# A change to a kernel

A Trainium2 kernel in Tile for eight cores. Each change is traced through the code before it is run; then its result is given, and at the end why.

## The inputs

From the reference program:

~~~python
D_MODEL = 1024
BATCH = 1
SEQ = 1024
DEPTH = 1
SB_HEADS = 8
SB_HEAD_DIM = 64
SB_WIDTH = SB_HEADS * SB_HEAD_DIM
SB_BLOCK = 128
GLA_HEADS = 4
GLA_DK = 64
GLA_DV = 128
GLA_KW = GLA_HEADS * GLA_DK
GLA_VW = GLA_HEADS * GLA_DV
GLA_RANK = 16
GLA_TAU = 16.0
GLA_CHUNK = 64
D_FF = 2816
CONV_WIDTH = 3
EPS = 1e-6
IN_SIZES = (SB_WIDTH, SB_WIDTH, SB_WIDTH,
            GLA_KW, GLA_KW, GLA_VW, GLA_VW,
            GLA_RANK,
            D_MODEL, D_MODEL)
IN_TOTAL = sum(IN_SIZES)
kernel_name = "hybrid_stickbreak_gla_convffn"
_drawn_inputs = setup_float32
def setup_float32(seed: int = 0) -> dict:
    key = jax.random.key(0)
    ks = jax.random.split(key, 16)
    f32 = jnp.float32
    def nrm(k, shape, scale):
        return jax.random.normal(k, shape, f32) * scale
    return {
        "x": jax.random.normal(ks[0], (BATCH, SEQ, D_MODEL), f32),
        "norm_mix_g": 1.0 + nrm(ks[1], (DEPTH, D_MODEL), 0.02),
        "w_in": nrm(ks[2], (DEPTH, D_MODEL, IN_TOTAL), D_MODEL ** -0.5),
        "b_gate": nrm(ks[3], (DEPTH, 2, D_MODEL), 0.02),
        "w_alpha_up": nrm(ks[4], (DEPTH, GLA_RANK, GLA_KW), GLA_RANK ** -0.5),
        "b_alpha": nrm(ks[5], (DEPTH, GLA_KW), 0.1),
        "gla_norm_g": 1.0 + nrm(ks[6], (DEPTH, GLA_VW), 0.02),
        "w_branch_sb": nrm(ks[7], (DEPTH, SB_WIDTH, D_MODEL), SB_WIDTH ** -0.5),
        "w_branch_gla": nrm(ks[8], (DEPTH, GLA_VW, D_MODEL), GLA_VW ** -0.5),
        "w_out": nrm(ks[9], (DEPTH, D_MODEL, D_MODEL), D_MODEL ** -0.5),
        "norm_ffn_g": 1.0 + nrm(ks[10], (DEPTH, D_MODEL), 0.02),
        "w_ffn_in": nrm(ks[11], (DEPTH, D_MODEL, 2 * D_FF), D_MODEL ** -0.5),
        "conv_w": nrm(ks[12], (DEPTH, CONV_WIDTH, D_FF), CONV_WIDTH ** -0.5),
        "conv_b": nrm(ks[13], (DEPTH, D_FF), 0.01),
        "w_ffn_out": nrm(ks[14], (DEPTH, D_FF, D_MODEL), D_FF ** -0.5),
        "norm_final_g": 1.0 + nrm(ks[15], (D_MODEL,), 0.02),
    }
def setup_float32(seed=0):
    import zlib
    import numpy as np
    out = dict(_drawn_inputs(seed))
    spreads = {}
    factors = {'norm_mix_g': 3.195,
     'b_gate': 8.0,
     'b_alpha': 3.611,
     'gla_norm_g': 8.0,
     'norm_ffn_g': 11.425,
     'conv_b': 31.669,
     'norm_final_g': 8.188}
    for name, (base, spread) in spreads.items():
        noise = np.random.default_rng([zlib.crc32(name.encode()), seed]).standard_normal(out[name].shape)
        drawn = base * np.exp(spread * noise) if base else spread * noise
        out[name] = __import__('jax').numpy.asarray(drawn.astype(out[name].dtype))
    for name, factor in factors.items():
        out[name] = (out[name] * factor).astype(out[name].dtype)
    return out
def setup_inputs():
    return {k: jnp.asarray(v).astype(jnp.bfloat16) for k, v in setup_float32(0).items()}
~~~

## The kernel

This version passes the check below.

~~~python
import numpy as np
import ml_dtypes
from concourse import bass, mybir
from concourse.libnrt import PhysicalAddress, get_dma_mask_from_physical, logical_to_physical_core_id
BF = mybir.dt.bfloat16
F16 = mybir.dt.float16
F32 = mybir.dt.float32
I32 = mybir.dt.int32
U16 = mybir.dt.uint16
ACTF = mybir.ActivationFunctionType
ALU = mybir.AluOpType
PSUM = bass.MemoryType.PSUM
P = 128
D = 1024
H = 512
EPS = 1e-6
CORES8 = ("core_a", "core_b", "hbm")
GROUPS = [list(range(8))]
FF = 352
JW = (128, 128, 96)
NEG = -30000.0
KP = (0, 1, 4, 5, 2, 3, 6, 7)
def input_shard_spec():
    return {
        "w_alpha_up": (None, None, ("core_a", "core_b")),
        "b_alpha": (None, ("core_a", "core_b")),
        "conv_w": (None, None, CORES8),
        "conv_b": (None, CORES8),
        "gla_norm_g": (None, CORES8),
    }
def _consts():
    s = np.arange(P)[:, None]
    t = np.arange(P)[None, :]
    t6 = np.arange(64)[None, :]
    same = (s // 64) == (t // 64)
    bf = np.concatenate(
        [
            (s == t).astype(np.float32),
            np.where(s >= t, NEG, 0.0),
            ((s % 64) <= t6).astype(np.float32),
            np.ones((P, 64), np.float32),
        ],
        axis=1,
    ).astype(ml_dtypes.bfloat16)
    f16 = np.concatenate(
        [
            np.where(s >= t, -1.0, 0.0),
            -np.ones((P, P)),
            np.where((s <= t) & same, -1.0 / 16, 0.0),
            np.where((s > t) & same, -1.0 / 16, 0.0),
        ],
        axis=1,
    ).astype(np.float16)
    f32 = np.concatenate([(s % n) == (t % n) for n in (64, 32)], axis=1).astype(np.float32)
    return bf, f16, f32
def kernel(tc, ins, outs):
    nc = tc.nc
    pe, act, dve, pool, sp = nc.tensor, nc.scalar, nc.vector, nc.gpsimd, nc.sync
    out = outs[0]
    w_in = ins["w_in"]
    bf_np, f16_np, f32_np = _consts()
    cbf_d = nc.inline_tensor(bf_np, name="cbf")
    cf16_d = nc.inline_tensor(f16_np, name="cf16")
    cf32_d = nc.inline_tensor(f32_np, name="cf32")
    def dep(i2, i1, sync):
        kind = mybir.DependencyClass.Sync if sync else mybir.DependencyClass.NoSync
        tc.add_manual_dep(
            i2.ins, i1.ins.name,
            mybir.DependencyInfo(kind, mybir.DependencyReason.DATA),
            reason="order",
        )
    with (
        tc.tile_pool(name="const", bufs=1) as cp,
        tc.tile_pool(name="wts", bufs=1) as wp,
        tc.tile_pool(name="acts", bufs=1) as ap,
        tc.tile_pool(name="work", bufs=1) as kp,
        tc.tile_pool(name="ps", bufs=6, space=PSUM) as pp,
        tc.tile_pool(name="psacc", bufs=1, space=PSUM) as pacc,
    ):
        def bank(dt=F32):
            return pp.tile([P, 512 if dt == F32 else 1024], dt, name="bank", tag="bank")
        def accb():
            return [pacc.tile([P, H], F32, name=f"acc{i}", tag=f"acc{i}") for i in range(2)]
        xnT = [ap.tile([P, 8, 8, 64], BF, name=f"xnT{h}") for h in range(2)]
        rxS = [ap.tile([64, 8, 64], BF, name=f"rxS{h}") for h in range(2)]
        rxG = ap.tile([P, 8, 2, 64], BF, name="rxG")
        gate = [ap.tile([P, 8, 2, 64], F16, name=f"gate{h}") for h in range(2)]
        hnT = xnT
        mR = [[ap.tile([P, 6 if j == 2 else 8, 64], BF, name=f"mR{h}{j}") for j in range(3)] for h in range(2)]
        gat = [t[:].rearrange("p r k t -> p r (k t)") for t in xnT]
        shared = [t[:] for t in (*xnT, *rxS, rxG, *gate, *mR[0], *mR[1])]
        NSEM = 20
        col_cm = tc.collective(replica_groups=GROUPS, shared_outs=shared, sems=NSEM)
        cc = col_cm.__enter__()
        E = mybir.EngineType
        man = tc.manual_schedule(engines={E.PE, E.Activation, E.DVE, E.Pool, E.SP})
        man.__enter__()
        sem_i = [0]
        def bcast(dst, src, full, **kw):
            s = cc.sems[sem_i[0]]
            sem_i[0] += 1
            inc = cc.remote_dma_broadcast_einops(dst, src, remote_sem=s, **kw)
            trig = cc.last_trigger
            cc.wait_inc(s, inc, acquire=[full])
            return trig
        x_t = [ap.tile([P, H], BF, name=f"x_t{h}") for h in range(2)]
        pid = sp.partition_id()
        c64 = sp.snap(pid * 64)
        for h in range(2):
            sp.dma_start(out=x_t[h][:], in_=ins["x"][0, bass.ds(c64 + h * 512, 64), :].rearrange("t (c f) -> c t f", c=2))
        def load_g(eng, src, nm):
            t = cp.tile([P, H], BF, name=nm)
            for ch in range(2):
                eng.dma_start(out=t[ch * 64:ch * 64 + 64, :], in_=src[:, ch * H:ch * H + H].to_broadcast([64, H]))
            return t
        pairm = cp.tile([P, P], F32, name="pairm")
        act.dma_start(out=pairm[:], in_=cf32_d[:, 0:P])
        gmix = load_g(act, ins["norm_mix_g"][0:1, :], "gmix")
        cbf = cp.tile([P, 2 * P + 128], BF, name="cbf_s")
        act.dma_start(out=cbf[:], in_=cbf_d[:, :])
        ident = cbf[:, 0:P]
        mneg = cbf[:, P:2 * P]
        cmask = cbf[:, 2 * P:2 * P + 64]
        onesb = cbf[:, 2 * P + 64:2 * P + 128]
        mhalf = cp.tile([P, 1], F32, name="mhalf")
        pool.memset(mhalf[:], -0.5)
        warm = cp.tile([P, 1], F32, name="warm")
        act.activation(warm[:], mhalf[:], ACTF.Softplus)
        w_a = wp.tile([P, 8, 320], BF, name="w_a", tag="w_a")
        w_sqk = wp.tile([P, 8, 128], BF, name="w_sqk")
        w_ga = wp.tile([P, 8, 16], BF, name="w_ga")
        w_gc = wp.tile([P, 8, 256], BF, name="w_gc")
        w_r = wp.tile([P, 8, 64], BF, name="w_r")
        def wcols(c, n):
            return w_in[0, :, bass.ds(c, n)].rearrange("(k p) c -> p k c", p=P)
        h64 = sp.snap((pid // 2) * 64)
        c128 = sp.snap(pid * 128)
        f352 = sp.snap(pid * FF)
        w_al = cp.tile([16, 64], BF, name="w_al")
        b_al = cp.tile([1, 64], BF, name="b_al")
        sp.dma_start(out=w_ga[:], in_=wcols(3072, 16))
        sp.dma_start(out=w_al[:], in_=ins["w_alpha_up"][0, :, :])
        sp.dma_start(out=b_al[:], in_=ins["b_alpha"][0:1, :])
        sp.dma_start(out=w_sqk[:, :, 0:64], in_=wcols(c64, 64))
        sp.dma_start(out=w_sqk[:, :, 64:128], in_=wcols(c64 + 512, 64))
        sp.dma_start(out=w_a[:, :, 64:128], in_=wcols(c64 + 1024, 64))
        sp.dma_start(out=w_a[:, :, 128:192], in_=wcols(c64 + 2048, 64))
        scr = [wp.tile([P, 8 * D], BF, name=f"scr{i}", tag=f"fo{i + 1}") for i in range(2)]
        scr_at = [0, 0]
        def carve(i, shape, dt):
            size = 4 if dt == F32 else 2
            n = 1
            for v in shape[1:]:
                n *= v
            o = scr_at[i]
            scr_at[i] += n * size // 2
            assert scr_at[i] <= 8 * D
            v = scr[i][0:shape[0], o:o + n * size // 2]
            if dt != BF:
                v = v.bitcast(dt)
            if len(shape) == 3:
                v = v.rearrange("p (a b) -> p a b", b=shape[2])
            return v
        epsb = cp.tile([P, 1], F32, name="epsb")
        pool.memset(epsb[:], EPS / 2)
        par_rows = [slice(0, 64), slice(64, 128)]
        G = slice(64, 128)
        def put_T(dst, tp, q):
            return dve.tensor_copy(
                dst[:, 4 * q:4 * q + 4, :].rearrange("p (c j) t -> p c j t", c=2),
                tp[:, q * 256:q * 256 + 256].rearrange("p (j c t) -> p c j t", j=2, c=2),
            )
        def norm_steps(src, g, dst):
            junk = kp.tile([P, H], BF, name="junk")
            ss = kp.tile([P, 1], F32, name="ss", bufs=2)
            act.activation(junk[:], src, ACTF.Square, accum_out=ss[:])
            yield
            pm = bank()
            pe.matmul(pm[:, 0:1], pairm[:], ss[:], start=True, stop=True)
            a = kp.tile([P, 1], F32, name="ra", bufs=2)
            dve.tensor_scalar(a[:], pm[:, 0:1], 1.0 / D, EPS, ALU.mult, ALU.add)
            r = kp.tile([P, 1], F32, name="rr", bufs=2)
            pool.tensor_tensor(r[:], a[:], mhalf[:, 0:1], ALU.pow)
            yield
            tp = bank(BF)
            s2 = [kp.tile([P, 256], BF, name=f"nrm_s{q}", bufs=2) for q in range(2)]
            for q in range(2):
                cs = slice(q * 256, q * 256 + 256)
                dve.scalar_tensor_tensor(s2[q][:], src[:, cs], r[:], g[:, cs], ALU.mult, ALU.mult)
            for q in range(2):
                for j in range(2):
                    pe.transpose(tp[:, (2 * q + j) * P:(2 * q + j + 1) * P], s2[q][:, j * P:(j + 1) * P], ident)
            yield
            for q in range(2):
                put_T(dst, tp, q)
        def run(g):
            for _ in g:
                pass
        xT = [ap.tile([P, 8, 64], BF, name=f"xT{h}") for h in range(2)]
        sq_j = kp.tile([P, H], BF, name="junk")
        x_ss = [kp.tile([P, 1], F32, name="ss", bufs=2) for _ in range(2)]
        x_pm = [bank() for _ in range(2)]
        x_a = [kp.tile([P, 1], F32, name="ra", bufs=2) for _ in range(2)]
        x_r = [kp.tile([P, 1], F32, name="rr", bufs=2) for _ in range(2)]
        x_s = [[kp.tile([P, 256], BF, name=f"nrm_s{q}", bufs=2) for q in range(2)] for _ in range(2)]
        wb = bank()
        def warm_up(n, cols=384):
            for _ in range(n):
                pe.matmul(wb[:, 0:cols], ident, cbf[:, 0:cols], start=True, stop=True)
        for h in range(2):
            act.activation(sq_j[:], x_t[h][:], ACTF.Square, accum_out=x_ss[h][:])
            pe.matmul(x_pm[h][:, 0:1], pairm[:], x_ss[h][:], start=True, stop=True)
            warm_up(7 - 2 * h, P)
        def x_rstd(h):
            dve.tensor_scalar(x_a[h][:], x_pm[h][:, 0:1], 1.0 / D, EPS, ALU.mult, ALU.add)
            pool.tensor_tensor(x_r[h][:], x_a[h][:], mhalf[:, 0:1], ALU.pow)
        def x_scale(h):
            for q in range(2):
                cs = slice(q * 256, q * 256 + 256)
                dve.scalar_tensor_tensor(x_s[h][q][:], x_t[h][:, cs], x_r[h][:], gmix[:, cs], ALU.mult, ALU.mult)
        def x_trans(h):
            tp = bank(BF)
            for q in range(2):
                for j in range(2):
                    pe.transpose(tp[:, (2 * q + j) * P:(2 * q + j + 1) * P], x_s[h][q][:, j * P:(j + 1) * P], ident)
            return [put_T(xT[h], tp, q) for q in range(2)]
        x_rstd(0)
        x_scale(0)
        x_rstd(1)
        trig_x = []
        gaw = carve(0, [16, 8, P], BF)
        for h in range(2):
            if h:
                x_scale(1)
            xc = x_trans(h)
            if h == 0:
                dep(sp.dma_start(out=w_a[:, :, 192:256], in_=wcols(h64 + 1792, 64)), xc[1], True)
                gap = bank(BF)
                for k in range(8):
                    pe.transpose(gap[0:16, k * P:(k + 1) * P], w_ga[:, k, :], ident)
                act.copy(gaw.rearrange("p k c -> p (k c)"), gap[0:16, :])
            else:
                alp = bank()
                for k in range(8):
                    pe.matmul(alp[:, k * 64:(k + 1) * 64], gaw[:, k, :], w_al[:], start=True, stop=True)
                act.copy(w_a[:, :, 0:64], alp[:].rearrange("p (k c) -> p k c", k=8))
            if h == 0:
                warm_up(1, P)
            warm_up(1)
            if h:
                trig_x.append(bcast(xnT[h][:], xT[h][:], xnT[h][:], repeat="R p k t -> S p R k t"))
            else:
                for q in range(2):
                    d = xnT[0][:, :, 4 * q:4 * q + 4, :]
                    t_ = bcast(d, xT[0][:, 4 * q:4 * q + 4, :], d, repeat="R p k t -> S p R k t")
                trig_x.append(t_)
        bulk = []
        depth = [3]
        def load(out_, in_, after=None):
            d = sp.dma_start(out=out_, in_=in_)
            dep(d, after or (bulk[-depth[0]] if len(bulk) >= 3 else trig_x[1]), True)
            if after is None:
                bulk.append(d)
        load(w_a[:, :, 256:320], wcols(h64 + 1536, 64), trig_x[1])
        cf16 = cp.tile([P, 4 * P], F16, name="cf16_s")
        load(cf16[:], cf16_d[:, :], trig_x[0])
        ntri = cf16[:, 0:P]
        nones = cf16[:, P:2 * P]
        triu = cf16[:, 2 * P:3 * P]
        tris = cf16[:, 3 * P:4 * P]
        bg = cp.tile([P, 2], BF, name="bg")
        load(bg[:], ins["b_gate"][0, :, bass.ds(c128, 128)].rearrange("g p -> p g"), trig_x[0])
        gng = cp.tile([P, 1], BF, name="gng")
        load(gng[64:128, :], ins["gla_norm_g"][0:1, :].rearrange("o p -> p o"), trig_x[0])
        load(w_gc[:, :, 0:128], wcols(c128 + 3088, 128), trig_x[1])
        load(w_gc[:, :, 128:256], wcols(c128 + 4112, 128), trig_x[1])
        load(w_r[:], wcols(c64 + 2560, 64), trig_x[1])
        w_br = wp.tile([P, 2, 4, D], BF, name="w_br")
        w_o = wp.tile([P, 8, D], BF, name="w_o")
        w_f = wp.tile([P, 8, 2 * FF], BF, name="w_f")
        w_fo = [wp.tile([P, 8, D], BF, name="w_fo0")]
        kp_ = lambda src: src.rearrange("(k p) c -> p k c", p=P)
        for br, nm in ((0, "w_branch_sb"), (1, "w_branch_gla")):
            for q in range(4):
                load(w_br[:, br, q:q + 1, :], kp_(ins[nm][0, q * P:(q + 1) * P, :]))
        cwb = cp.tile([P, 3, 4], BF, name="cwb")
        for j, w in enumerate(JW):
            load(cwb[0:w, j, 0:3], ins["conv_w"][0, :, j * P:j * P + w].rearrange("i p -> p i"), bulk[0])
            load(cwb[0:w, j, 3:4], ins["conv_b"][0:1, j * P:j * P + w].rearrange("o p -> p o"), bulk[0])
        gffn = load_g(sp, ins["norm_ffn_g"][0:1, :], "gffn")
        gfin = load_g(sp, ins["norm_final_g"][None, :], "gfin")
        pairm4 = cp.tile([P, P], F32, name="pairm4")
        load(pairm4[:], cf32_d[:, P:2 * P], bulk[0])
        gfin4 = cp.tile([P, 256], BF, name="gfin4")
        for c in range(4):
            load(gfin4[32 * c:32 * c + 32, :], ins["norm_final_g"][None, c * 256:c * 256 + 256].to_broadcast([32, 256]), bulk[0])
        for k in range(8):
            load(w_o[:, k:k + 1, :], kp_(ins["w_out"][0, k * P:(k + 1) * P, :]))
        def load_wf(after):
            n = len(bulk)
            for c0, src0, w in ((0, 0, FF), (FF, 2816 + 320, 32), (FF + 32, 2816, 320)):
                for k in range(0, 8, 4):
                    load(w_f[:, k:k + 4, c0:c0 + w], kp_(ins["w_ffn_in"][0, k * P:(k + 4) * P, bass.ds(f352 + src0, w)]))
                    if len(bulk) == n + 1:
                        dep(bulk[-1], after, True)
        wfo_v = ins["w_ffn_out"][0, :, :].rearrange("(r q) c -> q r c", r=8)
        def load_fo(j, rs=range(8), after=None):
            depth[0] = 2 if j < 2 else 4
            for r in rs:
                if j < 2:
                    load(w_fo[j][:, r:r + 1, :], wfo_v[j * P:j * P + P, r:r + 1, :])
                else:
                    load(w_fo[2][16 * r:16 * r + 16, 0:6, :], ins["w_ffn_out"][0, r * FF + 2 * P:(r + 1) * FF, :].rearrange("(a p) c -> p a c", p=16))
                if after is not None and r < rs[0] + 2:
                    dep(bulk[-1], after, True)
        qk = ap.tile([P, D], BF, name="qk")
        kq = ap.tile([P, D], BF, name="kq")
        gqp = carve(1, [P, 8, 64], BF)
        scq = cp.tile([P, 1], F32, name="scq")
        pool.memset(scq[0:64, :], 0.125)
        pool.memset(scq[64:128, :], 1.0)
        tok = ap.tile([P, 8, 192], BF, name="tok")
        lsp = carve(1, [P, H], F16)
        sv = lambda i: tok[:, i, 0:64]
        def tok_proj(h):
            for b in range(2):
                pt = bank()
                for i in (2 * b, 2 * b + 1):
                    c = (i % 2) * 256
                    for k in range(8):
                        for e in range(2):
                            pe.matmul(
                                pt[64 * e:64 * e + 64, c:c + 256],
                                xnT[h][:, 2 * i + e, k, :], w_a[:, KP[k], 0:256],
                                start=(k == 0), stop=False, skip_group_check=True,
                            )
                    for e in range(2):
                        pe.matmul(pt[64 * e:64 * e + 64, c:c + 64], onesb[0:1, :], b_al[:], start=False, stop=True, skip_group_check=True)
                i0 = 4 * h + 2 * b
                pv = pt[:].rearrange("p (i c) -> p i c", i=2)
                act.activation(lsp[:, i0 * 64:i0 * 64 + 128].rearrange("p (i c) -> p i c", i=2), pv[:, :, 0:64], ACTF.Softplus, scale=-1.0)
                dve.tensor_copy(tok[:, i0:i0 + 2, :], pv[:, :, 64:256])
                yield
        def qk_proj(h):
            ps = bank()
            for k in range(8):
                pe.matmul(ps[:], w_sqk[:, KP[k], :], xnT[h][:, :, k, :], start=(k == 0), stop=(k == 7))
                if k == 3:
                    yield
            c = slice(h * H, h * H + H)
            act.activation(qk[:, c], ps[:], ACTF.Identity, scale=scq[:])
            dve.tensor_copy(kq[64:128, c], qk[0:64, c])
            dve.tensor_copy(kq[0:64, c], qk[64:128, c])
        gqk = accb()
        def gqk_proj(h):
            for k in range(8):
                pe.matmul(gqk[h][:], w_a[:, KP[k], 192:320], xnT[h][:, :, k, :], start=(k == 0), stop=(k == 7))
                if k == 3:
                    yield
        def g4(r, h, par):
            return gqk[h][r, :].rearrange("p (m e t) -> p m e t", e=2, t=64)[:, :, par, :]
        bgh = cp.tile([P, 2], F32, name="bgh")
        gngh = cp.tile([P, 1], F32, name="gngh")
        gmsg = [ap.tile([P, 8, 2, 64], F16, name=f"gmsg{h}") for h in range(2)]
        def gates_pe(h, br, gp=None, ks=range(8)):
            gp = gp or bank()
            for k in ks:
                pe.matmul(gp[:], w_gc[:, KP[k], br * P:(br + 1) * P], xnT[h][:, :, k, :], start=(k == 0), stop=(k == 7))
            return gp
        def gates_act(h, br, gp):
            act.activation(gmsg[h][:, :, br, :], gp[:].rearrange("p (s t) -> p s t", t=64), ACTF.Tanh, bias=bgh[:, br:br + 1], scale=0.5)
        def gates_send(h):
            return bcast(gate[h][:], gmsg[h][:], gate[h][:], rearrange="R p S g t -> S p R g t")
        def blk(kb, qh):
            return max(kb * P, qh * 512), qh * 512 + 512
        pairs = [(1, 0), (0, 0), (3, 1), (2, 1), (1, 1), (0, 1)]
        spt = {}
        suf = {}
        def zmm(ps, kb, qh):
            lo, hi = blk(kb, qh)
            r = par_rows[kb % 2]
            pe.matmul(ps[:, 0:hi - lo], (qk if kb % 2 else kq)[r, kb * P:kb * P + P], (kq if kb % 2 else qk)[r, lo:hi], start=True, stop=False, skip_group_check=True)
        def zmask(ps, kb, qh, stop):
            if blk(kb, qh)[0] == kb * P:
                pe.matmul(ps[:, 0:P], ident, mneg, start=False, stop=stop, skip_group_check=True)
        def sb_z(m, qh):
            kbs = (2 * m + 1, 2 * m)
            zs = [bank() for _ in kbs]
            for z, kb in zip(zs, kbs):
                zmm(z, kb, qh)
            for z, kb in zip(zs, kbs):
                zmask(z, kb, qh, True)
            for z, kb in zip(zs, kbs):
                lo, hi = blk(kb, qh)
                s = ap.tile([P, hi - lo], F16, name=f"sp{kb}_{qh}")
                spt[kb, qh] = s
                act.activation(s[:, 0:hi - lo], z[:, 0:hi - lo], ACTF.Softplus)
        def sb_suf(m, qh):
            for kb in (2 * m + 1, 2 * m):
                if (kb + 1, qh) not in spt:
                    continue
                nlo, hi = blk(kb + 1, qh)
                s1 = spt[kb + 1, qh]
                if (kb + 1, qh) in suf:
                    plo, ps_ = suf[kb + 1, qh]
                    t = ap.tile([P, hi - nlo], F16, name=f"suf{kb}_{qh}")
                    if plo > nlo:
                        dve.tensor_copy(t[:, 0:plo - nlo], s1[:, 0:plo - nlo])
                    dve.tensor_tensor(t[:, plo - nlo:hi - nlo], s1[:, plo - nlo:hi - nlo], ps_[:, 0:hi - plo], ALU.add)
                    suf[kb, qh] = (nlo, t)
                else:
                    suf[kb, qh] = (nlo, s1)
        def r_proj():
            for k in range(8):
                for h in (0, 1):
                    pe.matmul(rp[par_rows[1 - h], :], w_r[:, KP[k], :], xnT[h][:, :, k, :], start=(k == 0), stop=(k == 7), skip_group_check=True)
                if k == 3:
                    yield
            act.activation(r_t[:], rp[:], ACTF.Tanh, scale=0.5)
        run(qk_proj(0))
        run(tok_proj(0))
        sb_z(1, 0)
        sb_z(0, 0)
        run(tok_proj(1))
        sb_suf(1, 0)
        sb_suf(0, 0)
        g = gqk_proj(0)
        next(g)
        sufp = bank()
        pe.matmul(sufp[:], tris, lsp[:], start=True, stop=True)
        cum = bank()
        for i in range(8):
            for par in range(2):
                pe.matmul(cum[par_rows[par], i * 64:(i + 1) * 64], lsp[:, i * 64:(i + 1) * 64], triu[:, par * 64:par * 64 + 64], start=True, stop=True)
        run(g)
        run(gqk_proj(1))
        ep = carve(1, [P, 8, 64], F32)
        em = carve(1, [P, 8, 64], F32)
        esuf = carve(1, [P, H], BF)
        f2 = lambda t: t[:].rearrange("p i t -> p (i t)")
        act.activation(esuf[:], sufp[:], ACTF.Exp)
        act.activation(f2(ep), cum[:], ACTF.Exp)
        act.activation(f2(em), cum[:], ACTF.Exp, scale=-1.0)
        r_t = carve(0, [P, H], BF)
        kte = carve(1, [P, H], BF)
        dve.tensor_tensor(kte[:].rearrange("p (i c) -> p i c", i=8), esuf[:].rearrange("p (i c) -> p i c", i=8), tok[:, :, 128:192], ALU.mult)
        dec = ap.tile([P, 8, 2], F32, name="dec")
        for vh in range(2):
            for par in range(2):
                dve.tensor_copy(dec[par_rows[vh], :, par], ep[par_rows[par], :, 63])
        pool.memset(dec[:, 0, 0:1], 0.0)
        dve.tensor_scalar(bgh[:], bg[:], 0.5, None, ALU.mult)
        dve.tensor_scalar(gngh[64:128, :], gng[64:128, :], 0.5, None, ALU.mult)
        st = carve(0, [P, H], F32)
        dsv = carve(0, [P, H], F32)
        dcv = carve(0, [P, H], F32)
        vn = lambda t: t[:].rearrange("p (v i e) -> p v i e", i=8, e=2)
        pool.tensor_copy(
            dcv[:].rearrange("p (v n) -> p v n", n=16),
            dec[:].rearrange("p i e -> p (i e)")[:, None, :].to_broadcast([P, 32, 16]),
        )
        q2 = carve(1, [P, 8, 64], BF)
        k2 = carve(1, [P, 8, 64], BF)
        attb = carve(1, [P, 8, 64], BF)
        stb = carve(0, [P, 8, 64], BF)
        u = carve(1, [P, 2, H], BF)
        msgG = ap.tile([P, 8, 2, 64], BF, name="msgG")
        sqf = carve(0, [P, 2, 512], BF)
        sq = sqf.rearrange("p h (s t) -> p h s t", t=64)
        def gla_dec(h):
            for par in range(2):
                act.activation(gqp[par_rows[par], 4 * h:4 * h + 4, :], g4(G, h, par), ACTF.Identity, scale=0.125)
            for par in range(2):
                dve.tensor_tensor(k2[par_rows[par], 4 * h:4 * h + 4, :], g4(par_rows[0], h, par), em[par_rows[par], 4 * h:4 * h + 4, :], ALU.mult)
            pool.tensor_tensor(q2[:, 4 * h:4 * h + 4, :], gqp[:, 4 * h:4 * h + 4, :], ep[:, 4 * h:4 * h + 4, :], ALU.mult)
        def gla_dst():
            ds = [bank() for _ in range(2)]
            for par in range(2):
                r = par_rows[par]
                for i in range(8):
                    for vh in range(2):
                        pe.matmul(ds[par][par_rows[vh], i * 32:i * 32 + 32], kte[r, i * 64:(i + 1) * 64], tok[r, i, 64 + vh * 32:96 + vh * 32], start=True, stop=True, skip_group_check=True)
            return ds
        def gla_scan(ds):
            for par in range(2):
                f = act.copy if par else dve.tensor_copy
                f(vn(dsv)[:, :, :, par], ds[par][:, 0:256].rearrange("p (i v) -> p v i", v=32))
            dve.tensor_tensor_scan(st[:], dcv[:], dsv[:], 0.0, ALU.mult, ALU.add)
        def gla_stb():
            for vh in range(2):
                r = par_rows[vh]
                cs = slice(vh * 32, vh * 32 + 32)
                (act.copy if vh else pool.tensor_copy)(stb[64:128, :, cs], vn(st)[r, :, :, 0].rearrange("p v i -> p i v"))
                dve.tensor_copy(stb[0:64, 1:8, cs], vn(st)[r, :, 0:7, 1].rearrange("p v i -> p i v"))
        def gla_att():
            a = bank()
            for i in range(8):
                for par in range(2):
                    r = par_rows[par]
                    pe.matmul(a[r, i * 64:(i + 1) * 64], k2[r, i, :], q2[r, i, :], start=True, stop=True, skip_group_check=True)
            return a
        def gla_mask(a):
            dve.tensor_tensor(
                attb[:], a[:].rearrange("p (i t) -> p i t", t=64),
                cmask[:, None, :].to_broadcast([P, 8, 64]), ALU.mult,
            )
        def gla_u():
            for h in range(2):
                r = par_rows[1 - h]
                dve.scalar_tensor_tensor(u[G, h, :], r_t[r, :], 1.0, rp[r, :], ALU.add, ALU.mult)
        ev2 = lambda t, par: t.rearrange("p (m e) t -> p m e t", e=2)[:, :, par, :]
        def gla_out():
            ogp = []
            for par in range(2):
                r = par_rows[par]
                og = bank()
                for i in range(8):
                    o = og[G, i * 64:(i + 1) * 64]
                    pe.matmul(o, tok[r, i, 64:128], attb[r, i, :], start=True, stop=(i == 0 and par == 0))
                    if i or par:
                        pe.matmul(o, stb[r, i, :], q2[r, i, :], start=False, stop=True)
                ogp.append(og[G, :].rearrange("p (m t) -> p m t", t=64))
                act.activation(
                    sq[:].rearrange("p h s t -> p (h s) t").rearrange("p (m e) t -> p m e t", e=2)[G, :, par, :],
                    ogp[par], ACTF.Square,
                )
            yield
            ssp = bank()
            for h in range(2):
                pe.matmul(ssp[par_rows[h], :], onesb[G, :], sq[G, h, :, :].rearrange("p s t -> p (s t)"), start=True, stop=True)
            for par in range(2):
                for h in range(2):
                    dve.scalar_tensor_tensor(
                        ev2(msgG[par_rows[h], :, 0, :], par), ogp[par][:, 4 * h:4 * h + 4, :], gngh[G, 0:1],
                        ev2(u[G, h, :].rearrange("p (s t) -> p s t", t=64), par), ALU.mult, ALU.mult,
                    )
            act.activation(msgG[:, :, 1, :], ssp[:].rearrange("p (s t) -> p s t", t=64), ACTF.Identity, bias=epsb[:], scale=1.0 / 128)
            bcast(rxG[:], msgG[:], rxG[:], rearrange="R p S g t -> S p R g t")
        oT = [ap.tile([P, 2, 4, 64], BF, name=f"oT{h}") for h in range(2)]
        def gla_norm():
            sv_ = rxG[:, :, 1, :].rearrange("p (m e) t -> p m e t", e=2)
            a = kp.tile([P, 4, 64], F32, name="na")
            rg = kp.tile([P, 4, 64], F32, name="nrg")
            dve.tensor_tensor(a[:], sv_[:, :, 0, :], sv_[:, :, 1, :], ALU.add)
            dve.reciprocal(a[:], a[:])
            act.activation(rg[:], a[:], ACTF.Sqrt)
            gv_ = rxG[:, :, 0, :].rearrange("p (m e) t -> p m e t", e=2)
            for h in range(2):
                r = par_rows[h]
                for e in range(2):
                    dve.tensor_tensor(oT[h][par_rows[e], 1, :, :], gv_[r, :, e, :], rg[r, :, :], ALU.mult)
        def branch(h, br):
            y = bank()
            for c in range(8):
                for m in range(4):
                    pe.matmul(y[:, c * 64:(c + 1) * 64], w_br[:, br, m, c * P:(c + 1) * P], oT[h][:, br, m, :], start=(m == 0), stop=(m == 3))
            return y
        y2w = wp.tile([P, 8 * 320], BF, name="y2w", tag="w_a")
        y2 = [y2w[:, h * 1024:(h + 1) * 1024].bitcast(F32).rearrange("p (c t) -> p c t", t=64) for h in range(2)]
        started = {}
        def sb_L(m, qh):
            kbs = (2 * m + 1, 2 * m)
            Ls = [bank() for _ in kbs]
            for L, kb in zip(Ls, kbs):
                zmm(L, kb, qh)
            ws = []
            for L, kb in zip(Ls, kbs):
                lo, hi = blk(kb, qh)
                has = (kb, qh) in suf
                zmask(L, kb, qh, False)
                pe.matmul(L[:, 0:hi - lo], ntri, spt[kb, qh][:, 0:hi - lo], start=False, stop=not has, skip_group_check=True)
                if has:
                    slo, sft = suf[kb, qh]
                    pe.matmul(L[:, slo - lo:hi - lo], nones, sft[:, 0:hi - slo], start=False, stop=True, skip_group_check=True)
                w = kp.tile([P, H], BF, name="wexp", bufs=4)
                act.activation(w[:, 0:hi - lo], L[:, 0:hi - lo], ACTF.Exp)
                ws.append(w)
            return m, qh, ws
        def sb_av(t, osb):
            m, qh, ws = t
            for w, kb in zip(ws, (2 * m + 1, 2 * m)):
                lo, hi = blk(kb, qh)
                key = (kb % 2, qh)
                pe.matmul(
                    osb[par_rows[kb % 2], lo - qh * H:hi - qh * H], sv(kb), w[:, 0:hi - lo],
                    start=key not in started, stop=(m == 0), skip_group_check=True,
                )
                started[key] = True
        msgS = [ap.tile([64, 8, 64], BF, name=f"msgS{h}") for h in range(2)]
        def sb_msg(h, osb):
            lo = P if h == 0 else 0
            odd = kp.tile([64, H], F32, name="odd")
            act.copy(odd[:, lo:H], osb[64:128, lo:H])
            mv = msgS[h][:].rearrange("p s t -> p (s t)")
            if lo:
                act.copy(mv[:, 0:lo], osb[0:64, 0:lo])
            dve.tensor_tensor(mv[:, lo:H], osb[0:64, lo:H], odd[:, lo:H], ALU.add)
            bcast(rxS[h][:], msgS[h][:], rxS[h][:], rearrange="R p S t -> S p R t")
        hres = [ap.tile([P, H], F32, name=f"hres{h}") for h in range(2)]
        hls = []
        hT = [ap.tile([P, 8, 64], BF, name=f"hT{h}") for h in range(2)]
        def mix_tail(h):
            sv4 = rxS[h][:].rearrange("p (m e) t -> p m e t", e=2)
            (pool.tensor_copy if h else act.copy)(oT[h][0:64, 0, :, :], sv4[:, :, 0, :])
            (pool if h else dve).tensor_copy(oT[h][64:128, 0, :, :], sv4[:, :, 1, :])
            yield
            ysb = branch(h, 0)
            yield
            y1 = kp.tile([P, 8, 64], F32, name="y1")
            yT = kp.tile([P, 8, 64], BF, name="yT")
            dve.scalar_tensor_tensor(y1[:], gate[h][:, :, 0, :], 1.0, ysb[:].rearrange("p (c t) -> p c t", t=64), ALU.add, ALU.mult)
            ygl = branch(h, 1)
            for q in range(2):
                cs = slice(4 * q, 4 * q + 4)
                dve.scalar_tensor_tensor(y2[h][:, cs, :], gate[h][:, cs, 1, :], 1.0, ygl[:, q * 256:q * 256 + 256].rearrange("p (c t) -> p c t", t=64), ALU.add, ALU.mult)
                dve.tensor_tensor(yT[:, cs, :], y1[:, cs, :], y2[h][:, cs, :], ALU.add)
            yield
            hp = bank()
            for k in range(8):
                for ch in range(2):
                    pe.matmul(hp[par_rows[ch], :], yT[:, k, :], w_o[:, k, ch * H:ch * H + H], start=(k == 0), stop=(k == 7), skip_group_check=True)
            dve.scalar_tensor_tensor(hres[h][:], hp[:], 0.5, x_t[h][:], ALU.mult, ALU.add)
            if h:
                hl = ap.tile([P, 2, 256], BF, name="hl", tag="gmsg0")
                hg0 = ap.tile([P, 256], F32, name="hg0", tag="gmsg1")
                hg1 = ap.tile([P, 256], F32, name="hg1")
                hls.extend((hl, hg0))
            g = norm_steps(hres[h][:], gffn, hT[h])
            next(g)
            yield
            next(g)
            yield
            run(g)
            trig_h.append(bcast(hnT[h][:], hT[h][:], hnT[h][:], repeat="R p k t -> S p R k t"))
            if h:
                for g_, t in enumerate((hg0, hg1)):
                    for c in range(4):
                        o = (c // 2) * 64 + 32 * g_
                        cs = slice((c % 2) * 256, (c % 2) * 256 + 256)
                        pool.tensor_copy(t[32 * c:32 * c + 32, :], hres[1][o:o + 32, cs])
                pool.tensor_copy(hl[:, 0, :], hg1[:])
                pool.tensor_tensor(hl[:, 1, :], hg1[:], hl[:, 0, :], ALU.subtract)
        cw = cp.tile([P, 3, 4], F32, name="cw")
        carry = cp.tile([P, 3, 2], F32, name="carry")
        def ffn_in(h, j):
            w = JW[j]
            pa, pg = bank(), bank()
            def mm(c0, ps, n):
                for k in range(8):
                    pe.matmul(ps[0:n, :], w_f[:, KP[k], c0:c0 + n], hnT[h][:, :, k, :], start=(k == 0), stop=(k == 7))
            mm(j * P, pa, P)
            cv = kp.tile([P, H], F32, name="cv", bufs=2)
            act.activation(cv[0:w, :], pa[0:w, :], ACTF.Identity, bias=cw[0:w, j, 3:4], scale=cw[0:w, j, 2:3])
            w1, w0 = cw[0:w, j, 1:2], cw[0:w, j, 0:1]
            yield
            dve.scalar_tensor_tensor(cv[0:w, 1:H], pa[0:w, 0:H - 1], w1, cv[0:w, 1:H], ALU.mult, ALU.add)
            dve.scalar_tensor_tensor(cv[0:w, 2:H], pa[0:w, 0:H - 2], w0, cv[0:w, 2:H], ALU.mult, ALU.add)
            if h == 0:
                dve.tensor_copy(carry[0:w, j, :], pa[0:w, H - 2:H])
            else:
                dve.scalar_tensor_tensor(cv[0:w, 0:1], carry[0:w, j, 1:2], w1, cv[0:w, 0:1], ALU.mult, ALU.add)
                dve.scalar_tensor_tensor(cv[0:w, 0:2], carry[0:w, j, :], w0, cv[0:w, 0:2], ALU.mult, ALU.add)
            ge = kp.tile([P, H], BF, name="ge", bufs=2)
            act.activation(ge[0:w, :], cv[0:w, :], ACTF.Gelu_apprx_tanh)
            if j < 2:
                mm(FF + 32 + j * P, pg, P)
            else:
                c0 = FF + 32 + 2 * P
                for k in range(8):
                    pe.matmul(pg[par_rows[k % 2], :], w_f[:, KP[k], c0:c0 + 64], hnT[h][:, :, k, :], start=(k < 2), stop=(k > 5), skip_group_check=True)
            yield
            mT = ap.tile([P, 8, 64], BF, name=f"mT{h}{j}", tag=("sp0_0", "sp4_1", "sp3_1", "sp2_1", "sp1_1", "sp0_1")[3 * h + j])
            m2 = mT[:].rearrange("p r t -> p (r t)")
            if j < 2:
                dve.tensor_tensor(m2, pg[:], ge[:], ALU.mult)
            else:
                g2 = kp.tile([64, H], F32, name="odd")
                act.copy(g2[:], pg[64:128, :])
                dve.tensor_tensor(m2[64:96, :], pa[96:128, :], ge[64:96, :], ALU.mult)
                dve.tensor_tensor(g2[:], pg[0:64, :], g2[:], ALU.add)
                dve.tensor_tensor(m2[0:64, :], g2[:], ge[0:64, :], ALU.mult)
            if j < 2:
                bcast(mR[h][j][:], mT[:], mR[h][j][:], rearrange="R p S t -> S p R t")
            else:
                bcast(mR[h][j][:], mT[0:w, :, :], mR[h][j][:], rearrange="R (a p) S t -> S (R p) a t", sizes={"p": 16})
        NR = (8, 8, 6)
        def ffn_out_mm(h, j):
            for r in range(NR[j]):
                for ch in range(2):
                    pe.matmul(
                        po2[h][par_rows[ch], :], mR[h][j][:, r, :], w_fo[j][:, r, ch * H:ch * H + H],
                        start=(j == 0 and r == 0), stop=(j == 2 and r == 5), skip_group_check=True,
                    )
                if r == 3:
                    yield
        def ffn_out_b(g, j):
            rows = [slice(32 * c, 32 * c + 32) for c in range(4)]
            if g and j == 0:
                for q in range(2):
                    pe.matmul(po2b[g], ident, hls[0][:, q, :], start=(q == 0), stop=False, skip_group_check=True)
            for r in range(NR[j]):
                for c in range(4):
                    pe.matmul(
                        po2b[g][rows[c], :], mR[1][j][:, r, 32 * g:32 * g + 32], w_fo[j][:, r, c * 256:c * 256 + 256],
                        start=(g == 0 and j == 0 and r == 0), stop=(j == 1 and r == 7), skip_group_check=True, tile_position=(0, 32 * c),
                    )
                if r == 3:
                    yield
        epsn = cp.tile([P, 1], F32, name="epsn")
        pool.memset(epsn[:], EPS)
        def final(src, n, pairs_m, gam, h, store, res=None):
            if res is not None:
                hs = kp.tile([P, H], F32, name="hs")[:, 0:n * 256]
                dve.tensor_tensor(hs, src, res, ALU.add)
                src = hs
            junk = kp.tile([P, H], BF, name="junk")
            ss = kp.tile([P, 1], F32, name="ss", bufs=2)
            act.activation(junk[:, 0:n * 256], src, ACTF.Square, accum_out=ss[:])
            yield
            pm = bank()
            pe.matmul(pm[:, 0:1], pairs_m[:], ss[:], start=True, stop=True)
            a = kp.tile([P, 1], F32, name="ra", bufs=2)
            r2 = kp.tile([P, 1], F32, name="rr", bufs=2)
            if n == 2:
                dve.tensor_scalar(a[:], pm[:, 0:1], 1.0 / D, EPS, ALU.mult, ALU.add)
                pool.tensor_tensor(r2[:], a[:], mhalf[:, 0:1], ALU.pow)
            else:
                act.activation(a[:], pm[:, 0:1], ACTF.Sqrt, bias=epsn[:], scale=1.0 / D)
                dve.reciprocal(r2[:], a[:])
            g0 = fin_at[0]
            fin_at[0] += n
            fo = ap.tile([P, H], BF, name=f"fo{g0}", tag=("suf3_1", None, "suf2_1", "suf1_1")[g0])
            w = n * 256
            flat = xnT[g0 // 2][:].rearrange("p r k t -> p (r k t)")
            o = (g0 % 2) * 2048
            gq = flat[:, o:o + 8 * w].rearrange("p (r c) -> p r c", r=8)
            sem = cc.sems[sem_i[0]]
            sem_i[0] += 1
            dve.scalar_tensor_tensor(fo[:, 0:w], src, r2[:], gam[:, 0:w], ALU.mult, ALU.mult)
            for arm in tc.SwitchCoreId([E.Pool], n=128):
                rank = arm.logical % 8
                phys = [logical_to_physical_core_id(arm.logical - rank + r) for r in range(8)]
                to = PhysicalAddress.from_phys(phys[0])
                if rank:
                    cc.remote_dma(
                        gq[:, rank, :], fo[:, 0:w], remote_sem=sem, pid=to.pnc, routing_id=to.rid,
                        dma_engine_mask=get_dma_mask_from_physical(phys[rank], phys[0]),
                    )
                else:
                    inc = sum(get_dma_mask_from_physical(phys[r], phys[0]).bit_count() for r in range(1, 8))
                    pool.tensor_copy(gq[:, 0, :], fo[:, 0:w])
                    cc.wait_inc(sem, inc, acquire=[gq[:, 1:8, :]])
            store(gq)
        fin_at = [0]
        def store_a(gq):
            for ch in range(2):
                sp.dma_start(out=out[0, 0:H, ch * H:ch * H + H].rearrange("(r t) f -> t r f", t=64), in_=gq[par_rows[ch], :, :])
        def store_b(g):
            def put(gq):
                for c in range(4):
                    (act if g and c % 2 else sp).dma_start(
                        out=out[0, H:2 * H, c * 256:c * 256 + 256].rearrange("(r e t) f -> e t r f", e=2, t=32)[g],
                        in_=gq[32 * c:32 * c + 32, :, :],
                    )
            return put
        trig_h = []
        ds = gla_dst()
        gla_dec(0)
        a1 = sb_L(1, 0)
        gla_dec(1)
        a2 = sb_L(0, 0)
        gla_scan(ds)
        os2 = accb()
        osA, osB = os2
        rp = osB
        gr = r_proj()
        next(gr)
        a = gla_att()
        gla_mask(a)
        gla_stb()
        run(gr)
        sb_av(a1, osA)
        sb_av(a2, osA)
        gla_u()
        sb_msg(0, osA)
        go = gla_out()
        next(go)
        gates_act(0, 0, gates_pe(0, 0))
        run(go)
        gates_act(0, 1, gates_pe(0, 1))
        load_wf(gates_send(0))
        tailA = mix_tail(0)
        next(tailA)
        gates_act(1, 0, gates_pe(1, 0))
        gla_norm()
        next(tailA)
        run(qk_proj(1))
        next(tailA)
        sb_z(3, 1)
        sb_suf(3, 1)
        sb_z(2, 1)
        sb_suf(2, 1)
        next(tailA)
        sb_z(1, 1)
        sb_z(0, 1)
        gp11 = gates_pe(1, 1, None, range(4))
        next(tailA)
        gates_pe(1, 1, gp11, range(4, 8))
        b1 = sb_L(3, 1)
        sb_suf(1, 1)
        run(tailA)
        sb_suf(0, 1)
        for j, w in enumerate(JW):
            dve.tensor_copy(cw[0:w, j, :], cwb[0:w, j, :])
        load_fo(0, range(8), trig_h[0])
        for j in (1, 2):
            w_fo.append(wp.tile([P, 8, D], BF, name=f"w_fo{j}", tag=f"fo{j}"))
        load_fo(1, range(6))
        gates_act(1, 1, gp11)
        gates_send(1)
        b2 = sb_L(2, 1)
        sb_av(b1, osB)
        b3 = sb_L(1, 1)
        sb_av(b2, osB)
        b4 = sb_L(0, 1)
        sb_av(b3, osB)
        sb_av(b4, osB)
        sb_msg(1, osB)
        tailB = mix_tail(1)
        f = ffn_in(0, 0)
        next(f)
        next(tailB)
        next(f)
        next(tailB)
        run(f)
        next(tailB)
        f = ffn_in(0, 1)
        next(f)
        next(tailB)
        next(f)
        next(tailB)
        run(f)
        f = ffn_in(0, 2)
        next(f)
        run(tailB)
        load_fo(1, range(6, 8), trig_h[1])
        load_fo(2)
        run(f)
        po2 = accb()
        run(ffn_out_mm(0, 0))
        om = ffn_out_mm(0, 1)
        next(om)
        run(ffn_in(1, 0))
        run(om)
        f = ffn_in(1, 2)
        next(f)
        run(ffn_out_mm(0, 2))
        fa = final(po2[0][:], 2, pairm, gfin, 0, store_a, hres[0][:])
        next(f)
        next(fa)
        run(f)
        f = ffn_in(1, 1)
        next(f)
        run(fa)
        run(f)
        sq_warm = kp.tile([P, 1], F32, name="sqw")
        act.activation(sq_warm[:], epsn[:], ACTF.Sqrt)
        po2b = [po2[1][:, 0:256], bank()[:, 0:256]]
        run(ffn_out_b(0, 0))
        run(ffn_out_b(0, 2))
        run(ffn_out_b(1, 0))
        ob = ffn_out_b(1, 2)
        next(ob)
        run(ffn_out_b(0, 1))
        f0 = final(po2b[0], 1, pairm4, gfin4, 1, store_b(0), hls[1][:])
        next(f0)
        run(ob)
        ob = ffn_out_b(1, 1)
        next(ob)
        run(f0)
        run(ob)
        run(final(po2b[1], 1, pairm4, gfin4, 1, store_b(1)))
        man.__exit__(None, None, None)
        col_cm.__exit__(None, None, None)
~~~

## The check

Each version is built for the chip and then run in the instruction-level simulator with its race detector on. The run must end, and the outputs must be finite and agree with the reference within bounds. A version can fail by a data race, a semaphore race, a deadlock, NaN or inf, wrong values, a read of memory that it has not written, or a refusal by the build. The simulator fills memory that was never written with NaN and refuses most reads of bytes that still belong to an earlier tile. Tile gives a tile its slot at its first write; tiles of one tag take their slots in the order in which the code first writes them, while other ready work may be reordered; a deadlock over slots is found when the kernel is built.

## Change 1, to the kernel above

~~~diff
--- before.py
+++ after.py
@@ -736,7 +736,7 @@
             gq = flat[:, o:o + 8 * w].rearrange("p (r c) -> p r c", r=8)
             sem = cc.sems[sem_i[0]]
             sem_i[0] += 1
-            dve.scalar_tensor_tensor(fo[:, 0:w], src, r2[:], gam[:, 0:w], ALU.mult, ALU.mult)
+            (pool if n == 2 else dve).scalar_tensor_tensor(fo[:, 0:w], src, r2[:], gam[:, 0:w], ALU.mult, ALU.mult)
             for arm in tc.SwitchCoreId([E.Pool], n=128):
                 rank = arm.logical % 8
                 phys = [logical_to_physical_core_id(arm.logical - rank + r) for r in range(8)]
@@ -854,9 +854,9 @@
         run(om)
         f = ffn_in(1, 2)
         next(f)
+        next(f)
         run(ffn_out_mm(0, 2))
         fa = final(po2[0][:], 2, pairm, gfin, 0, store_a, hres[0][:])
-        next(f)
         next(fa)
         run(f)
         f = ffn_in(1, 1)
~~~

### Trace

1. Hunks.
 - `final`: the product writing `fo` goes to Pool when `n == 2`. It touches `src`, `r2`, `gam`, `fo` (tag `suf3_1`), the Pool queue, and the sends that follow.
 - Main sequence: the second `next(f)` of `ffn_in(1, 2)` moves ahead of `run(ffn_out_mm(0, 2))` and the creation of `fa`. It touches `pg` (tag `bank`), `ge`, `cv`, `carry`, `po2[0]`.

2. Which calls take the Pool branch? `final(po2[0][:], 2, pairm, gfin, 0, store_a, hres[0][:])` is the only call with n = 2. `po2[0]` is PSUM, which GpSimd cannot touch. But `res` is `hres[0][:]`, so `dve.tensor_tensor(hs, src, res, ALU.add)` runs and `src = hs` rebinds the name to an F32 SBUF tile of [128, 512]. The Pool operands are then `hs` F32, `r2` [128,1] F32, `gfin` BF [128,512] and `fo` BF [128,512], all SBUF. The last `final`, which passes no `res` and keeps a PSUM source, has n = 1 and stays on `dve`. The PSUM suspicion closes on that rebinding.

3. Is the instruction itself allowed on Pool? The Trainium skill does not say whether the scalar-tensor-tensor form is decoded there; it puts elementwise work on that engine as slower, not forbidden. The printed code runs mixed F32/BF `pool.tensor_tensor` for `q2` and `pow` for `r2`, but no Pool op with a pointer scalar. This remains a build risk without a line that settles it.

4. Is `r2` complete when Pool reads it? `pool.tensor_tensor(r2[:], a[:], mhalf[:, 0:1], ALU.pow)` immediately precedes it on Pool. The GPSIMD page of the Trainium skill warns that consecutive Pool instructions do not order different cores. Here partition p of `r2` is written and read by the same core, p // 16: core 0 handles 0–15 in both, core 7 handles 112–127 in both. No core crossing occurs, and Tile tracks the read-after-write on `r2`.

5. Does the send see finished `fo`? On ranks 1–7, `cc.remote_dma(gq[:, rank, :], fo[:, 0:w], ...)` is now issued by the engine that wrote `fo`, and queue order alone would not be completion. The access is through the tile `fo`, so Tile records Pool write before DMA read and must emit a completion wait; `manual_schedule` fixes order, and no hand semaphore guarded this edge before. On rank 0, `pool.tensor_copy(gq[:, 0, :], fo[:, 0:w])` keeps every partition on its own core. The internals of `SwitchCoreId` are unseen.

6. Slot of `fo0`: tag `suf3_1`, 512 F16 = 1024 bytes; `fo` is 512 BF = 1024 bytes. The first write remains at the same code position, merely on Pool. Earlier readers are the DVE adds and the `nones` matmul of `sb_L(3, 1)`, all before it. No space change.

7. Could Pool block itself? Its order is: broadcast of `mT12` in `run(f)`, then in `run(fa)` `pow`, the new product, the sends, and on rank 0 `cc.wait_inc`. The broadcast of `mT11` follows. The product needs `hs` from DVE and `r2`, both issued earlier. Peers' sends do not need rank 0's later `mT11`. No cycle.

8. Hunk two on PE. Before: `pa` matmuls, 12 + 12 `po2[0]` matmuls for r = 0..5 and two halves except the `if r == 3` pause, then 8 `pg` matmuls. Correction: six r times two halves is 12 matmuls total, and `run` ignores the pause. Now the 8 `pg` matmuls come first. `ffn_out_mm` requests no `bank`, and `pm` of `final` is first written only at `run(fa)`, so bank order stays `pa`, `pg`, then the (1, 1) banks and `pm`.

9. Inputs for the earlier `pg`: `w_f` columns 640..703 and `hnT[1]`, the latter already used by `pa`. k = 0 and 1 start rows 0–63 and 64–127; k = 6 and 7 stop them. `po2[0]` is a different bank, so no accumulation bits are shared.

10. DVE and ACT order: taps, `carry`, `ge` already preceded the `hs` add and Square, because the old `next(f)` stood before `next(fa)`. Three generator advances remain: two `next`, one `run`. `mR[0][2]`'s broadcast is much earlier, so delaying its consumer creates no loop. The peers' write to `xnT[0]` is unaffected, since `pg` reads `xnT[1]`.

11. Weighing: values, order and slots all hold. The riskiest new access is the DMA read of Pool-written `fo`, closed by the tracked operand `fo[:, 0:w]` in `cc.remote_dma`. The remaining doubt is a refusal of the Pool instruction at build. The forecast is a pass.

Verdict before the run: it passes the check (chance of passing: 70 in 100).

### Result

The version was refused by the build.

~~~text
ValueError: I-1422: Engine Pool is invalid for TensorScalarPtr instruction. Must be DVE. A scalar_tensor_tensor runs only on the Vector engine (DVE), and the compiler refuses the program. Use nc.vector.scalar_tensor_tensor
~~~

## Trying a fix

Step 3 left open this build risk: the scalar-tensor-tensor form on Pool. The build refuses I-1422, the `TensorScalarPtr` made by `scalar_tensor_tensor` with `r2[:]` on Pool. The repair is to keep the `n == 2` product on Pool without a `scalar_tensor_tensor`, through `pool.tensor_tensor`, which `q2` already uses.

~~~diff
--- before.py
+++ after.py
@@ -737,5 +737,9 @@
             sem = cc.sems[sem_i[0]]
             sem_i[0] += 1
-            (pool if n == 2 else dve).scalar_tensor_tensor(fo[:, 0:w], src, r2[:], gam[:, 0:w], ALU.mult, ALU.mult)
+            if n == 2:
+                pool.tensor_tensor(src, src, gam[:, 0:w], ALU.mult)
+                pool.tensor_tensor(fo[:, 0:w], src, r2[:].to_broadcast([P, w]), ALU.mult)
+            else:
+                dve.scalar_tensor_tensor(fo[:, 0:w], src, r2[:], gam[:, 0:w], ALU.mult, ALU.mult)
             for arm in tc.SwitchCoreId([E.Pool], n=128):
                 rank = arm.logical % 8
~~~

Both products are now two-tensor Pool instructions, with `r2` as a stride-zero tensor. The first overwrites `hs` in F32, after Square has read it; the second rounds once into `fo`. No tile is added, and the next `hs` waits for work already issued on Pool. The new risk is the broadcast along the last dimension, printed nowhere in exactly this form, or a fault the refusal hid. Both weigh little against the traced order. Chance of passing: 85 in 100.

The patched version passed the check.

The pass confirms that the build accepts both `pool.tensor_tensor` forms, the last-dimension broadcast of `r2[:]` included, though the patched version was not run on a chip. The patch cures the fault for the check. It keeps the product on Pool and gives up its single instruction: two now run after `pow`, the first overwriting `hs`. The moved `next(f)` was not tested alone.

## Why change 1 failed

The rule that decides the case comes from the build's message: a `scalar_tensor_tensor` runs only on the Vector engine. Where the operands lie and which dtypes they have play no part. Before the change, this product was on `dve` for every `n`, as every other printed `scalar_tensor_tensor` is, so no such instruction was issued on Pool.

On a chip. The build refuses this version, so no program exists and nothing reaches a chip.

The trace in hindsight. Step 3 asked the right question, noted that the code runs no "Pool op with a pointer scalar", and then left it as "a build risk without a line that settles it"; step 11 weighed it below the pass. That elementwise work is called slower on GpSimd does not show that every elementwise form exists there. The printed code gave a strong hint but no proof: every `scalar_tensor_tensor` in it is on `dve`, while the compute instructions on Pool are `memset`, `tensor_copy` and `tensor_tensor`, even where Pool already produces `r2`. The patched version stays within those forms.

Step 8 first wrote "12 + 12" and rightly corrected it to 12: `ffn_out_mm(0, 2)` issues 6 · 2 = 12 of the (8 + 8 + 6) · 2 = 44 matmuls into `po2[0]`. Its bank order is loose at the end: with and without the change, `pm` is first written between `pa` and `pg` of `ffn_in(1, 1)`, not after both. Step 6 misnames one of the slot's earlier readers: the 3 in `suf3_1` is `kb`, so its `nones` matmul is in `sb_L(1, 1)`, which handles `kb` 3 and 2, while `sb_L(3, 1)` handles 7 and 6; both still come before `fo0`. Step 7 lists `cc.wait_inc` in Pool's order, but as called here it executes nothing and itself holds no engine: rank 0's later accesses to `gq[:, 1:8, :]` wait for the count. None of these slips bears on the result, and the run of the patched version showed no second fault.

To carry over. A `scalar_tensor_tensor` runs only on the Vector engine. When a change moves any instruction to another engine, check that its form exists there before tracing its data; legal memory and dtypes do not make it so.
